# A change to a kernel

A Trainium2 kernel in Tile. Each change is traced through the code before it is run; then its result is given, and at the end why.

## The inputs

From the reference program:

~~~python
D_MODEL = 1024
BATCH = 1
SEQ = 256
DEPTH = 2
D_MIX = D_MODEL
HEAD_DIM = 64
RWKV_WIDTH = D_MIX // 2
RWKV_HEADS = RWKV_WIDTH // HEAD_DIM
MOBA_WIDTH = D_MIX - RWKV_WIDTH
MOBA_HEADS = MOBA_WIDTH // HEAD_DIM
DECAY_LORA = 64
ICLR_LORA = 64
GATE_LORA = 128
RWKV_PROJ = 3 * RWKV_WIDTH + DECAY_LORA + ICLR_LORA + GATE_LORA
MOBA_PROJ = 3 * MOBA_WIDTH
D_PROJ = RWKV_PROJ + MOBA_PROJ
LNX_EPS = 64e-5
MOBA_BLOCK = 256
MOBA_TOPK = 3
MOBA_Q_CHUNK = 16
REL_BUCKETS = 32
REL_MAX_DISTANCE = 1024
MEM_LEN = 256
XATTN_HEADS = 4
XATTN_HEAD_DIM = D_MODEL // XATTN_HEADS
D_FF = ((8 * D_MODEL // 3 + 127) // 128) * 128
FFN_RES_WEIGHT = 0.5
NORM_EPS = 1e-6
kernel_name = "hybrid_rwkv7_moba_macaron"
_drawn_inputs = setup_inputs
def setup_inputs(seed: int = 0) -> dict:
    key = jax.random.key(seed)
    ks = iter(jax.random.split(key, 40))
    f32 = jnp.float32
    def nrm(shape, scale):
        return scale * jax.random.normal(next(ks), shape, f32)
    def dense(fan_in, fan_out):
        return nrm((DEPTH, fan_in, fan_out), fan_in ** -0.5)
    def gain(n):
        return 1.0 + nrm((DEPTH, n), 0.02)
    W = RWKV_WIDTH
    return {
        "x": nrm((BATCH, SEQ, D_MODEL), 1.0),
        "mem": nrm((BATCH, MEM_LEN, D_MODEL), 1.0),
        "rel_bias": nrm((MOBA_HEADS, REL_BUCKETS), 0.5),
        "final_norm_g": 1.0 + nrm((D_MODEL,), 0.02),
        "ffn1_norm_g": gain(D_MODEL),
        "ffn1_w_in": dense(D_MODEL, 2 * D_FF),
        "ffn1_w_out": dense(D_FF, D_MODEL),
        "mix_norm_g": gain(D_MODEL),
        "w_mix_in": dense(D_MODEL, D_PROJ),
        "w_mix_out": dense(D_MIX, D_MODEL),
        "rwkv_mu": jax.random.uniform(next(ks), (DEPTH, RWKV_PROJ), f32),
        "rwkv_w0": jnp.linspace(-6.0, -1.0, W, dtype=f32)[None, :] + nrm((DEPTH, W), 0.1),
        "rwkv_w_up": nrm((DEPTH, DECAY_LORA, W), 0.5 * DECAY_LORA ** -0.5),
        "rwkv_a0": nrm((DEPTH, W), 0.1),
        "rwkv_a_up": dense(ICLR_LORA, W),
        "rwkv_g_up": dense(GATE_LORA, W),
        "rwkv_k_k": 0.85 + nrm((DEPTH, W), 0.02),
        "rwkv_k_a": 1.0 + nrm((DEPTH, W), 0.02),
        "rwkv_r_k": nrm((DEPTH, RWKV_HEADS, HEAD_DIM), 0.1),
        "rwkv_ln_g": gain(W),
        "rwkv_ln_b": nrm((DEPTH, W), 0.02),
        "xattn_norm_g": gain(D_MODEL),
        "mem_norm_g": gain(D_MODEL),
        "xattn_w_q": dense(D_MODEL, D_MODEL),
        "xattn_w_kv": dense(D_MODEL, 2 * D_MODEL),
        "xattn_w_o": dense(D_MODEL, D_MODEL),
        "ffn2_norm_g": gain(D_MODEL),
        "ffn2_w_in": dense(D_MODEL, 2 * D_FF),
        "ffn2_w_out": dense(D_FF, D_MODEL),
    }
def setup_inputs(seed=0):
    import zlib
    import numpy as np
    out = dict(_drawn_inputs(seed))
    spreads = {}
    factors = {'final_norm_g': 3.007,
     'ffn1_norm_g': 4.018,
     'rwkv_w_up': 2.992,
     'rwkv_a0': 2.693,
     'rwkv_k_k': 8.0,
     'rwkv_k_a': 4.998,
     'rwkv_ln_g': 5.605,
     'rwkv_ln_b': 5.243,
     'xattn_norm_g': 8.0,
     'mem_norm_g': 8.0,
     'ffn2_norm_g': 5.361}
    for name, (base, spread) in spreads.items():
        noise = np.random.default_rng([zlib.crc32(name.encode()), seed]).standard_normal(out[name].shape)
        drawn = base * np.exp(spread * noise) if base else spread * noise
        out[name] = jnp.asarray(drawn.astype(out[name].dtype))
    for name, factor in factors.items():
        out[name] = (out[name] * factor).astype(out[name].dtype)
    return out
~~~

## The kernel

This version passes the check below. Parts that the changes do not touch are left out, as marked.

~~~python
import math
from functools import partial
from itertools import islice
from contextlib import ExitStack, nullcontext
import concourse.bass as bass
import concourse.tile as tile
from concourse import mybir
FT = mybir.dt.float32
FR = mybir.dt.float32r
I32 = mybir.dt.int32
AF = mybir.ActivationFunctionType
OP = mybir.AluOpType
AX = mybir.AxisListType
D = 1024
S = 256
L = 2
DFF = 2816
NB = DFF // 256
KT = D // 128
CH = 64
NCH = S // CH
NORM_EPS = 1e-6
LNX_EPS = 64e-5
DECAY_C = math.exp(-0.5)
NEG = -1e30
XA, XBB, XY = 1.3, 0.0, 1.2
XI, XM, XC, XG = 1.0, 2.6, 1.2, 1.0
SQ = 3
AF_, AO = (7, 5), (3, 3)
HN, HM = 2, ("square", "scaled")
CU = {"b": 1, "ffn": 1, "out": 1, "tail": 2, "a": 2, "q": 2, "qk": 1, "v": 1, "w": 1}
RS = -0.5 * (3.0 / 8.0) ** 3
WB = 5
HEAP = {"e": 15, "xn": 4, "kv": 2, "sv": 2, "mo": 6, "ym": 2}
SMALL = {"k1": 6, "k2": 4, "k3": 2, "k4": 4, "n16": 4, "n8": 4, "n1": 6, "nr": 4}
BANKS = {"acc": 4, "tr": 2, "pm": 2}
G_FFN1, G_MIX, G_XA, G_MEM, G_FFN2 = 0, 8, 16, 24, 32
P_MU, P_W0, P_A0, P_KK, P_KA, P_RK, P_LNG, P_LNB = 40, 54, 58, 62, 66, 70, 74, 78
NPAR = 82
C_ID, C_MB, C_MK, C_BO, C_IND, C_SCAN, C_EYE, C_PAR = 0, 128, 256, 384, 512, 514, 770, 1026
NCON = 1028
def body(tc, ctx, I, out):
    nc = tc.nc
    cons = ctx.enter_context(tc.tile_pool(name="cons", bufs=1))
    wp = ctx.enter_context(tc.tile_pool(name="wp", bufs=1))
    hp = ctx.enter_context(tc.tile_pool(name="hp", bufs=1))
    sp = ctx.enter_context(tc.tile_pool(name="sp", bufs=1))
    ps = ctx.enter_context(tc.tile_pool(name="ps", bufs=1, space=bass.MemoryType.PSUM))
    dr = ctx.enter_context(tc.tile_pool(name="dr", bufs=1, space=bass.MemoryType.DRAM))
    V = nc.vector
    A = nc.scalar
    count = [0]
    loads = []
    marks, hold = {}, []
    def nm(p):
        count[0] += 1
        return f"{p}{count[0]}"
    def H(shape, dt=FT, name="h", tag="e"):
        return hp.tile(shape, dt, name=nm(name), tag=tag, bufs=HEAP[tag])
    def SM(shape, dt=FT, name="s", tag="sm"):
        return sp.tile(shape, dt, name=nm(name), tag=tag, bufs=SMALL.get(tag, 8))
    def BANK(tag):
        return ps.tile([128, 512], FT, name=nm(tag), tag=tag, bufs=BANKS[tag])
    def tt(out_, a, b, op):
        return V.tensor_tensor(out=out_, in0=a, in1=b, op=op)
    def stt(out_, a, s, b, op0, op1):
        V.scalar_tensor_tensor(out_, a, s, b, op0=op0, op1=op1)
    def copy(out_, in_, **k):
        return A.activation(out_, in_, AF.Copy, **k)
    def split(hi, lo, src):
        c = copy(hi, src)
        tt(lo, src, hi.bitcast(FT), OP.subtract)
        return c.ins
    def in_two(z):
        return z[:, 0:256], z[:, 256:512]
    def after(ins):
        return tc.issue_after(ins[0]) if ins else nullcontext()
    def mm(o, a, b, start=True, stop=True):
        nc.tensor.matmul(o, a, b, start=start, stop=stop, skip_group_check=True)
    def mm3(o, a, b, first, last):
        mm(o, a[0], b[0], first, False)
        mm(o, a[0], b[1], False, False)
        mm(o, a[1], b[0], False, last)
    def load(src, cuts, heap=False):
        raw = wp.tile([128, 2048], FT, name=nm("raw"), tag="raw", bufs=2)
        loads.append(nc.sync.dma_start(raw, src).ins)
        halves, pieces = [], []
        for i in range(2):
            if heap:
                hi, lo = (H([128, 1024], FR, "wb") for _ in range(2))
            else:
                hi, lo = (wp.tile([128, 1024], FR, name=nm(t), tag=t, bufs=WB) for t in ("whi", "wlo"))
# ... lines 93 to 98 left out
    def unit(src, cuts, heap=False, behind=()):
        halves, pieces = preload.pop() if preload else load(src, cuts, heap)
        with ExitStack() as st:
            if hold and hold.pop():
                for m in HM:
                    st.enter_context(tc.issue_after(marks[m]))
            for i, z in enumerate(pieces):
                with after(behind if 2 * i >= len(pieces) else []):
                    split(*z)
        return halves
    def rsqrt(v, n, tag):
        r = SM([128, n], name="rs", tag=tag)
        t = SM([128, n], name="rt", tag=tag)
        V.tensor_scalar(r.bitcast(I32), v.bitcast(I32), -0.5, float(0x5F3759DF), op0=OP.mult, op1=OP.add)
        def square():
            if n == 1:
                stt(t, r, v, r, OP.mult, OP.mult)
            else:
                tt(t, r, r, OP.mult)
                tt(t, t, v, OP.mult)
        square()
        stt(t, t, -10.0 / 3.0, t, OP.add, OP.mult)
        stt(r, t, 5.0, r, OP.add, OP.mult)
        square()
        stt(r, t, -3.0 * (8.0 / 3.0) ** 2, r, OP.add, OP.mult)
        return r
    x = [cons.tile([128, D], FT, name=f"x{t}") for t in range(2)]
    con = cons.tile([128, NCON], FT, name="con")
    par = cons.tile([128, L, NPAR], FT, name="par")
    nc.scalar.dma_start(par[:, 0, 0:8], I["params"][:, 0, 0:8])
    ident = con[:, C_ID:C_ID + 128]
    omu = cons.tile([128, L, 14], FT, name="omu")
    aux = cons.tile([128, L, 12], FT, name="aux")
    def constants(i):
        with tc.issue_after(loads[-1]):
            c = slice(128 + 225 * i, 353 + 225 * i)
            nc.sync.dma_start(con[:, c], I["consts"][:, c])
    def aux_params():
        with tc.issue_after(loads[-1]):
            nc.sync.dma_start(par[:, 0, 8:NPAR], I["params"][:, 0, 8:NPAR])
            nc.sync.dma_start(par[:, 1, :], I["params"][:, 1, :])
        V.tensor_scalar(omu, par[:, :, P_MU:P_MU + 14], -1.0, 1.0, op0=OP.mult, op1=OP.add)
        V.tensor_scalar(aux[:, :, 0:4], par[:, :, P_KK:P_KK + 4], -RS, None, op0=OP.mult)
        V.tensor_scalar(aux[:, :, 4:8], par[:, :, P_KA:P_KA + 4], -1.0, None, op0=OP.mult)
        V.tensor_scalar(aux[:, :, 8:12], par[:, :, P_LNG:P_LNG + 4], RS, None, op0=OP.mult)
    def norm_rows(xt):
        ss = SM([128, 2], name="ss", tag="n2")
        for n in range(2):
            junk = SM([128, 512], name="junk", tag="k2")
            marks["square"] = A.activation(junk, xt[:, n * 512:(n + 1) * 512], AF.Square, scale=1.0 / 32.0,
                                           accum_out=ss[:, n:n + 1]).ins
        v = SM([128, 1], name="v", tag="n1")
        V.tensor_scalar(v, ss[:, 0:1], ss[:, 1:2], NORM_EPS, op0=OP.add, op1=OP.add)
        return rsqrt(v, 1, "n1")
    def spread(rs):
        p = BANK("tr")
        for t, r in enumerate(rs):
            rb = SM([128, 128], name="rb", tag="k1")
            V.tensor_scalar(rb, r.to_broadcast([128, 128]), RS, None, op0=OP.mult)
            nc.tensor.transpose(p[:, t * 128:(t + 1) * 128], rb, ident)
        rT = H([128, S], name="rT", tag="mo")
        copy(rT, p[:, 0:S])
        return rT
    def norm_T(xt, t, put):
        r = norm_rows(xt)
        for n in range(2):
            xs = SM([128, 512], name="xs", tag="k2")
            marks["scaled"] = V.tensor_scalar(xs, xt[:, n * 512:(n + 1) * 512], r, RS, op0=OP.mult,
                                              op1=OP.mult).ins
            p = BANK("tr").rearrange("p (k t) -> p k t", k=4)
            for k in range(4):
                nc.tensor.transpose(p[:, k, :], xs[:, k * 128:(k + 1) * 128], ident)
            put(n, p)
    def XT(tag="xn"):
        return [H([128, 2, 2, S], FR, "xt", tag) for _ in range(4)]
    def tok(xT, k, t):
        return tuple(xT[k // 2][:, k % 2, i, t * 128:(t + 1) * 128] for i in range(2))
    def feat(xT, k):
        return tuple(xT[k // 2][:, k % 2, i, :] for i in range(2))
    def put_pair(xT, j, src):
        split(xT[j][:, :, 0, :], xT[j][:, :, 1, :], src)
    def normed(g):
        xT = []
        def do(t, pieces=()):
# ... lines 183 to 185 left out
            def put(n, p):
                for k in range(4):
                    kk = 4 * n + k
                    hi, lo = tok(xT, kk, t)
                    with after(last[-1:]):
                        c = copy(hi, p[:, k, :], scale=g[:, kk:kk + 1]).ins
                    stt(lo, p[:, k, :], g[:, kk:kk + 1], hi.bitcast(FT), OP.mult, OP.subtract)
                    if pieces:
                        with after([c]):
                            last.append(split(*pieces[kk]))
            norm_T(x[t], t, put)
            return last
        return xT, do
    def proj_b(xT, ws):
        ws = [tuple(a.rearrange("p (k n) -> p k n", k=2) for a in h) for h in ws]
        acc = []
        for t in range(2):
            acc.append(BANK("acc"))
            for k in range(KT):
                mm3(acc[t], tok(xT, k, t), tuple(a[:, k % 2, :] for a in ws[k // 2]),
                    k == 0, k == KT - 1)
            yield acc[t]
    ready = []
    def ahead(src, u):
        if u == 0:
            ready.clear()
        ready.extend(unit(src[u], CU["b"], True))
    def col_a(acc, xT, w):
        w = tuple(a.rearrange("p (k m) -> p k m", k=KT) for a in w)
        for k in range(KT):
            mm3(acc, tuple(a[:, k, :] for a in w), feat(xT, k), k == 0, k == KT - 1)
    def proj_a(xT, src, cuts):
        acc = BANK("acc").rearrange("p (c t) -> p c t", c=2)
        for c, w in enumerate(unit(src, cuts)):
            col_a(acc[:, c, :], xT, w)
        return acc
    def proj_out(lhs, src, nk, scale, post, following=None, split_tail=False):
        acc = [[BANK("acc") for _ in range(2)] for _ in range(2)]
        nu = nk // 2
        def do(w, k, t, n):
            mm3(acc[t][n], lhs(k, t), tuple(a[:, n * 512:(n + 1) * 512] for a in w),
                k == 0, k == nk - 1)
# ... lines 228 to 239 left out
        for t in range(2):
# ... lines 241 to 244 left out
            for n in range(2):
# ... lines 246 to 250 left out
                else:
                    tt(xs, acc[t][n], xs, OP.add)
            post(t)
            if t and following is not None:
                hold[:] = [1] * HN
            yield
    def run(gen):
        for _ in gen:
            pass
    def ffn(xT, w_in, w_out, post, following, early=None, first=None, scale=None):
        early = early or {}
        hT = [None] * (DFF // 256)
        def put_h(j, i, p):
            if hT[j] is None:
                hT[j] = H([128, 2, 2, S], FR, "hT")
            split(hT[j][:, i, 0, :], hT[j][:, i, 1, :], p)
        p = BANK("tr").rearrange("p (k t) -> p k t", k=2)
        for t, acc in enumerate(first or proj_b(xT, ready)):
            h = SM([128, 256], name="h", tag="k1")
            A.activation(h, acc[:, 0:256], AF.Silu, **({"scale": scale[0][t]} if scale else {}))
            tt(h, acc[:, 256:512], h, OP.mult)
            for k in range(2):
                nc.tensor.transpose(p[:, k, t * 128:(t + 1) * 128], h[:, k * 128:(k + 1) * 128], ident)
        hT[0] = H([128, 2, 2, S], FR, "hT")
        put_pair(hT, 0, p)
# ... lines 276 to 300 left out
        mems.extend(H([128, 4, S], name="memT", tag="sv") for _ in range(2))
# ... lines 302 to 323 left out
    def mem_load(l):
        if l == 0:
            return mems
        m = [H([128, 4, S], name="memT", tag="sv") for _ in range(2)]
        for n in range(2):
            nc.gpsimd.dma_start(m[n].rearrange("p c t -> p (c t)"), scr_mem[n])
        return m
    def mem_operand(m):
        mT = XT()
        for j in range(4):
            src = m[j // 2][:, 2 * (j % 2):2 * (j % 2) + 2, :]
            copy(mT[j][:, :, 0, :], src)
            marks["memory" if j else "first"] = tt(mT[j][:, :, 1, :], src, mT[j][:, :, 0, :].bitcast(FT), OP.subtract).ins
        return mT
    def xattn(l, xT, kTf, vx, post, following):
# ... lines 339 to 345 left out
        P_ = {}
        def scores(h):
            put_pair(qT, h, proj_a(xT, I["w_q"][l, h], CU["q"]))
            s = BANK("pm").rearrange("p (t m) -> p t m", t=2)
            for t in range(2):
                for k in range(2):
                    mm3(s[:, t, :], tok(qT, 2 * h + k, t), feat(kT, 2 * h + k), k == 0, k == 1)
            m = SM([128, 2], name="m", tag="n2")
            V.tensor_reduce(m, s, axis=AX.X, op=OP.max)
            V.tensor_scalar(m, m, -1.0 / 16.0, None, op0=OP.mult)
            e = SM([128, 2, S], name="e", tag="k2")
# ... lines 357 to 364 left out
        def mixv(h):
            e = P_[h]
            p = BANK("tr").rearrange("p (k t) -> p k t", k=2)
            for t in range(2):
                for k in range(2):
                    nc.tensor.transpose(p[:, k, t * 128:(t + 1) * 128],
                                        e[:, t, k * 128:(k + 1) * 128], ident)
            pT = tuple(SM([128, 2, S], FR, name="pT", tag="k2") for _ in range(2))
            split(pT[0], pT[1], p)
            o = BANK("pm").rearrange("p (c t) -> p c t", c=2)
            for c in range(2):
                for k in range(2):
# ... lines 377 to 382 left out
        for h in range(4):
            scores(h)
            if h:
                mixv(h - 1)
        og = proj_out(lambda k, t: tok(oT, k, t), I["w_o"][l], KT, None, post, following)
        next(og)
        mixv(3)
        run(og)
    scr_t = dr.tile([8, 384], FT, name="scr_t")
    scr_b = dr.tile([128, 8 * 384], FT, name="scr_b")
    table = []
    def bias_load():
        oh = SM([32, S], name="oh", tag="k2")
        rel = SM([32, 8], name="rel", tag="n16")
        table.extend((rel, oh))
        with tc.issue_after(loads[-1]):
            nc.sync.dma_start(oh, I["onehot"])
            nc.sync.dma_start(rel, I["rel_t"])
    def moba_bias():
        rel, oh = table
        u = SM([8, 384], name="u", tag="k2")
        V.memset(u[:, 256:384], NEG)
        p = BANK("pm")
        mm(p[0:8, 0:S], rel, oh)
        copy(u[:, 0:S], p[0:8, 0:S], scale=8.0)
        nc.gpsimd.dma_start(scr_t, u)
    def bias_copies(i):
        t = scr_t[:, :]
        with tc.issue_after(loads[-1]):
            nc.gpsimd.dma_start(scr_b[16 * i:16 * i + 16],
                                bass.AP(tensor=t.tensor, offset=t.offset, ap=[[0, 16], [1, 8 * 384]]))
    def moba(qT, kT, v, yT):
        scr = scr_b[:, :]
        cols = (slice(0, 128), slice(128, 384))
        probs, pTs = {}, {}
        def load_bias(p):
            if p < 4:
                bias[p] = SM([128, 2, S], name="bp", tag="k3")
                nc.gpsimd.dma_start(bias[p], bass.AP(
                    tensor=scr.tensor, offset=scr.offset + 2 * p * 384 + 127,
                    ap=[[8 * 384 - 1, 128], [384, 2], [1, S]]))
        bias = {}
        load_bias(0)
        yield 0.0
        def scores(p):
            load_bias(p + 1)
            s = [BANK("acc") for _ in range(2)]
            for t in range(2):
                for e in range(2):
                    r = half(e)
                    mm(s[e][:, cols[t]], qT[p // 2][r, p % 2, t * 128:(t + 1) * 128],
                       kT[p // 2][r, p % 2, 0:(t + 1) * 128])
            probs[p] = []
# ... lines 436 to 448 left out
        def turned(p):
            lg = probs.pop(p)
            q = [BANK("acc")[:, 0:384].rearrange("p (k t) -> p k t", k=3) for _ in range(2)]
            for e in range(2):
                for k in range(3):
                    nc.tensor.transpose(q[e][:, k, :], lg[e][:, k * 128:(k + 1) * 128], ident)
            pT = [SM([128, 3, 128], name="mpT", tag="k4") for _ in range(2)]
            for e in range(2):
                copy(pT[1 - e], q[1 - e])
            pTs[p] = pT
        def values(p):
            pT = pTs.pop(p)
            o = BANK("acc")
            for t in range(2):
                for k in range(t + 1):
                    for e in range(2):
                        h = 2 * p + e
                        mm(o[half(e), t * 128:(t + 1) * 128], v[k][:, h * 64:h * 64 + 64],
                           pT[e][:, t + k, :], k == 0, k == t)
            split(yT[0][:, p, :], yT[1][:, p, :], o[:, 0:S])
        scores(0)
        yield 1.0
        for p in range(4):
            if p < 3:
                scores(p + 1)
                yield 1.0
            turned(p)
            yield 0.7
            values(p)
            yield 1.0
    scr_mem = dr.tile([2, 128, D], FT, name="scr_mem")
    UA = cons.tile([128, 16, 32], FT, name="UA")
    nc.gpsimd.memset(UA, 0.0)
    def half(e):
        return slice(e * 64, e * 64 + 64)
    def rwkv(l, xT, yT):
        P = lambda c, p: par[:, l, c + p:c + p + 1]
        X = lambda c, p: aux[:, l, c + p:c + p + 1]
        f2 = lambda z: z.rearrange("p c t -> p (c t)")
        ch = lambda z: z.rearrange("p c (n t) -> p c n t", n=NCH)
        ups = H([128, 1024], name="ups")
        nc.gpsimd.dma_start(ups, I["ups"][l])
        def shifted(u, dst):
            acc = proj_a(xT, I["w_mixa"][l, u], CU["a"])
            for c in range(2):
                ct = 2 * u + c
                copy(dst[:, c, :], acc[:, c, :], scale=omu[:, l, ct:ct + 1])
                stt(dst[:, c, 1:S], acc[:, c, 0:S - 1], P(P_MU, ct), dst[:, c, 1:S], OP.mult, OP.add)
        wa = SM([128, 2, S], name="wa", tag="k2")
        shifted(0, wa)
        A.activation(wa[0:64, 0, :], wa[0:64, 0, :], AF.Tanh)
        A.activation(wa[:, 1, :], wa[:, 1, :], AF.Sigmoid)
        k, r, v = (H([128, 4, S], name="rkv") for _ in range(3))
        shifted(1, k[:, 0:2])
        sg, a, g, G1 = (H([128, 4, S], name=n) for n in ("sg", "a", "g", "G1"))
        low = [[BANK(tag).rearrange("p (c t) -> p c t", c=2) for _ in range(2)] for tag in ("pm", "tr")]
        for p in range(4):
            for which in range(2):
                rr = half(which)
                mm(low[p // 2][which][:, p % 2, :], ups[rr, p * 128:(p + 1) * 128], wa[rr, 0, :])
        for p in range(4):
            for which in range(2):
                A.activation((sg, a)[which][:, p, :], low[p // 2][which][:, p % 2, :], AF.Sigmoid,
                             bias=P((P_W0, P_A0)[which], p))
        for j in range(2):
            ac = BANK("acc").rearrange("p (c t) -> p c t", c=2)
            for c in range(2):
                p = 2 * j + c
                mm(ac[:, c, :], ups[:, 512 + p * 128:512 + (p + 1) * 128], wa[:, 1, :])
            for c in range(2):
                V.tensor_scalar(G1[:, 2 * j + c, :], ac[:, c, :], X(8, 2 * j + c), None, op0=OP.mult)
            copy(g[:, 2 * j:2 * j + 2, :], ac)
        shifted(2, k[:, 2:4])
        kk = H([128, 4, S], name="kk")
        sq = H([128, 4, S], name="sq")
        for p in range(4):
            V.tensor_scalar(kk[:, p, :], k[:, p, :], X(0, p), None, op0=OP.mult)
        A.activation(sq, kk, AF.Square, scale=1.0 / RS)
        Lc = H([128, 4, S], name="Lc")
        for p in range(4):
            V.tensor_tensor_scan(Lc[:, p, :], con[:, C_SCAN:C_SCAN + S], sg[:, p, :], 0.0,
                                 op0=OP.mult, op1=OP.add)
        G = H([128, 4, S], name="G")
        A.activation(G, Lc, AF.Exp, scale=-DECAY_C)
        Gi = H([128, 4, S], name="Gi")
        A.activation(Gi, Lc, AF.Exp, scale=DECAY_C)
        shifted(3, r[:, 0:2])
        pn = BANK("pm")
        for t in range(2):
            for p in range(4):
                mm(pn[:, t * 8 + 2 * p:t * 8 + 2 * p + 2], sq[:, p, t * 128:(t + 1) * 128],
                   con[:, C_IND:C_IND + 2])
        nv = SM([128, 16], name="nv", tag="n16")
        V.tensor_scalar(nv, pn[:, 0:16], 1e-24, None, op0=OP.max)
        rn = rsqrt(nv, 16, "n16")
        rb = H([128, 16, 64], name="rb")
        V.tensor_copy(rb, rn[:, :, None].to_broadcast([128, 16, 64]))
        km = H([128, 4, S], name="km")
        for p in range(4):
            A.activation(km[:, p, :], a[:, p, :], AF.Identity, bias=X(4, p), scale=P(P_KA, p))
        stt(f2(km), f2(km), 1.0, f2(k), OP.add, OP.mult)
        shifted(4, r[:, 2:4])
        for j in range(2):
            nb = BANK("tr").rearrange("p (c t) -> p c t", c=2)
            for c in range(2):
                for t in range(2):
                    s0 = t * 8 + 2 * (2 * j + c)
                    nc.tensor.transpose(nb[:, c, t * 128:(t + 1) * 128], rb[:, s0:s0 + 2, :], ident)
            tt(kk[:, 2 * j:2 * j + 2, :], nb, kk[:, 2 * j:2 * j + 2, :], OP.mult)
        stt(f2(a), f2(a), -1.0, f2(kk), OP.mult, OP.mult)
        shifted(5, v[:, 0:2])
        shifted(6, v[:, 2:4])
        pv = lambda z, cp: ch(z)[:, :, 2 * cp:2 * cp + 2, :].rearrange("p c n t -> p n c t")
        uc = lambda e: slice(e * 64, e * 64 + 64)
        dc = lambda e: slice((1 - e) * 64, (1 - e) * 64 + 64)
        BK = [H([128, 2, 4, 128], name="BK") for _ in range(2)]
        for cp in range(2):
            tt(BK[cp][:, :, :, 0:64], pv(a, cp), pv(Gi, cp), OP.mult)
            tt(BK[cp][:, :, :, 64:128], pv(km, cp), pv(Gi, cp), OP.mult)
        BV = km
        for p in range(4):
            stt(BV[:, p, :], r[:, p, :], P(P_RK, p), km[:, p, :], OP.mult, OP.mult)
        ZL = [[None, None] for _ in range(2)]
        for cp in range(2):
            two = lambda z: ch(z)[:, :, 2 * cp:2 * cp + 2, :]
            tt(two(kk)[:, :, :, 1:64], two(kk)[:, :, :, 1:64], two(G)[:, :, :, 0:63], OP.mult)
            tt(two(r), two(r), two(G), OP.mult)
            for e in range(2):
                hs = half(e)
                ZL[e][cp] = H([128, 2, 4, 128], name="ZL")
                copy(ZL[e][cp][hs, :, :, uc(e)], pv(kk, cp)[hs])
                copy(ZL[e][cp][hs, :, :, dc(e)], pv(r, cp)[hs])
        yield XA
        yield XBB
        XB = [H([128, 2, 4, 128], name="XB") for _ in range(2)]
        BT = [H([128, 2, 4, 128], name="BT") for _ in range(2)]
        quads = [slice(32 * b, 32 * b + 32) for b in range(4)]
        UD = SM([128, 16, 4, 4, 2], name="UD", tag="k2")
        for c in range(NCH):
            cp, cc = divmod(c, 2)
            pxs = [BANK(("pm", "tr")[cc]).rearrange("p (c t) -> p c t", c=4) for _ in range(2)]
            for p in range(4):
                for e in range(2):
                    hs = half(e)
                    for i in range(2):
                        mm(pxs[i][half(e ^ i), p, :], BK[cp][hs, cc, p, half(i)], ZL[e][cp][hs, cc, p, :])
            tt(XB[cp][:, cc], pxs[0], con[:, None, C_MB:C_MB + 128].to_broadcast([128, 4, 128]), OP.mult)
            for e in range(2):
                ho = half(1 - e)
                tt(ZL[e][cp][ho, cc], pxs[1][ho], con[ho, None, C_MK:C_MK + 128].to_broadcast([64, 4, 128]),
                   OP.mult)
            yield 2 * XY
            if cc:
                for b in range(4):
                    c0 = (b // 2) * 64 + (b % 2) * 32
                    z = XB[cp][quads[b], :, :, c0:c0 + 32]
                    copy(UD[quads[b], :, 2 * cp:2 * cp + 2].rearrange("p i n c b -> p (n c) b i"),
                         z.rearrange("p n c (b i) -> p (n c) b i", b=2))
                    r16 = slice(32 * b, 32 * b + 16)
                    nc.gpsimd.tensor_copy(UA[r16, cp * 8:cp * 8 + 8, 16:32],
                                          z[0:16, :, :, 16:32].rearrange("p n c t -> p (n c) t"))
        yield None
        UT = SM([128, 16, 2, 16], name="UT", tag="k2")
        V.transpose(UT.rearrange("p i b j -> p (i b j)"), UD.rearrange("p i n c b -> p (i n c b)"))
        both = SM([128, 512], name="both", tag="k2")
        ub, mb = (z.rearrange("p (a b) -> p a b", a=16) for z in in_two(both))
        ud, md = (z.rearrange("p (x r) -> p x r", x=2)[:, :, c:c + 128].rearrange(
            "p x (a b) -> p x a b", a=8)[:, :, :, c:c + 8] for z, c in ((both[:, 0:272], 0), (both[:, 240:512], 8)))
        par2 = [con[:, C_PAR + i:C_PAR + i + 1] for i in range(2)]
        ubT = ub.rearrange("p i j -> p j i")
        V.tensor_scalar(ubT, UT[:, :, 0, :], par2[0], None, op0=OP.mult)
        stt(ubT, UT[:, :, 1, :], par2[1], ubT, OP.mult, OP.add)
        nc.gpsimd.tensor_copy(mb, con[:, C_EYE:C_EYE + 256].rearrange("p (a b) -> p a b", a=16))
        for c in range(NCH):
            cp, cc = divmod(c, 2)
            pb = BANK(("tr", "pm")[cc]).rearrange("p (c t) -> p c t", c=4)
            for p in range(4):
                nc.tensor.transpose(pb[:, p, :], BK[cp][:, cc, p, :], ident)
            copy(BT[cp][:, cc, :, 0:64], pb[:, :, 0:64])
            for e in range(2):
                copy(BT[cp][half(1 - e), cc, :, 64:128], pb[half(e), :, 64:128])
        for i in range(6, -1, -1):
            n = 7 - i
            if n == 1:
                V.tensor_copy(md[:, :, 7, 6], ud[:, :, 6, 7])
                continue
            pr = SM([128, 2, n, n], name="pr", tag="k1")
            with after([marks["memory"]] if n == 2 else []):
                tt(pr, md[:, :, i + 1:8, i + 1:8],
                   ud[:, :, i, None, i + 1:8].to_broadcast([128, 2, n, n]), OP.mult)
            V.tensor_reduce(md[:, :, i + 1:8, i], pr, axis=AX.X, op=OP.add)
            yield 2 * XI
        lo, hi = slice(0, 8), slice(8, 16)
        pr = SM([128, 8, 8, 8], name="pr", tag="k2")
        um2 = SM([128, 8, 8], name="um2", tag="k1")
        tt(pr, mb[:, hi, None, hi].to_broadcast([128, 8, 8, 8]),
           ub[:, None, lo, hi].to_broadcast([128, 8, 8, 8]), OP.mult)
        V.tensor_reduce(um2, pr, axis=AX.X, op=OP.add)
        yield 2 * XI
        pr = SM([128, 8, 8, 8], name="pr", tag="k2")
        tt(pr, um2[:, :, None, :].to_broadcast([128, 8, 8, 8]),
           mb[:, lo, lo].rearrange("p l c -> p c l")[:, None, :, :].to_broadcast([128, 8, 8, 8]), OP.mult)
        V.tensor_reduce(mb[:, hi, lo], pr, axis=AX.X, op=OP.add)
        M, W2 = (SM([128, 16, 32], name=n, tag="k2") for n in ("M", "W2"))
        for z, zz in ((mb.rearrange("p a b -> p b a"), M), (mb, W2)):
            ex = SM([128, 16, 2, 16], name="ex", tag="k2")
            for b in range(2):
                V.tensor_scalar(ex[:, :, b, :], z, par2[b], None, op0=OP.mult)
            marks["inverse"] = V.transpose(zz.rearrange("p n (b i) -> p i n b", b=2), ex.rearrange("p i b j -> p (i b j)")).ins
        W = H([128, 16, 64], name="W")
        for e in range(2):
            nc.gpsimd.memset(W[e * 64 + 32:e * 64 + 64, :, 0:32], 0.0)
        SV = []
        pvt = []
        def values(c):
            if c >= NCH:
                return
            sv = H([128, 4, 2, 2, 64], name="SV", tag="sv")
            t, f = divmod(c, 2)
            if f == 0:
                pvt[:] = [BANK("tr").rearrange("p (c t) -> p c t", c=4)]
                for p in range(4):
                    nc.tensor.transpose(pvt[0][:, p, :], v[:, p, t * 128:(t + 1) * 128], ident)
            for e in range(2):
                copy(sv[half(1 - e), :, e, :, :],
                     pvt[0][half(f), :, None, e * 64:e * 64 + 64].to_broadcast([64, 4, 2, 64]))
            SV.append(sv)
        values(0)
        for e in range(2):
            nc.gpsimd.memset(SV[0][half(e), :, e, 0, :], 0.0)
        hq = [slice(e * 64, e * 64 + 32) for e in range(2)]
        hr = [slice(e * 64 + 32, e * 64 + 64) for e in range(2)]
        def inverse(cp):
            ix = slice(cp * 8, cp * 8 + 8)
            at = lambda i: cp * 8 + i
            T1, TB = (SM([128, 8, 32], name=n, tag="k1") for n in ("T1", "TB"))
            p1 = BANK("tr")[:, 0:256].rearrange("p (c t) -> p c t", c=8)
            for i in range(8):
                for q in quads:
                    mm(p1[q, i, :], UA[q, at(i), :], M[q, at(i), :])
            copy(T1, p1)
            yield XM
            p2, p3 = (z.rearrange("p (c t) -> p c t", c=8) for z in in_two(BANK("tr")))
            for i in range(8):
                for q in hq:
                    mm(p3[q, i, :], W2[q, at(i), :], T1[q, i, :])
            for q in hq:
                tt(M[q, ix, :], p3[q], M[q, ix, :], OP.add)
            yield XM / 2
            for i in range(8):
                for q in quads:
                    mm(p2[q, i, :], T1[q, i, :], W2[q, at(i), :])
            for z, c in ((hr, slice(32, 64)), (hq, slice(0, 32))):
                for q in z:
                    tt(W[q, ix, c], p2[q], W2[q, ix, :], OP.add)
            yield XM / 2
            p4 = BANK("tr")[:, 0:256].rearrange("p (c t) -> p c t", c=8)
            for i in range(8):
                for e in range(2):
                    mm(p4[hr[e], i, :], XB[cp][hq[e], i // 4, i % 4, e * 64 + 32:e * 64 + 64],
                       M[hq[e], at(i), :])
            for e in range(2):
                copy(TB[hr[e]], p4[hr[e]])
            yield XM
            p5 = BANK("tr")[:, 0:256].rearrange("p (c t) -> p c t", c=8)
            for i in range(8):
                for e in range(2):
                    mm(p5[hq[e], i, :], TB[hr[e], i, :], W[hr[e], at(i), 32:64])
            for e in range(2):
                copy(W[hq[e], ix, 32:64], p5[hq[e]])
# ... lines 719 to 722 left out
        for j in range(2):
            pb = BANK("pm").rearrange("p (c t) -> p c t", c=2)
            for c in range(2):
                mm(pb[:, c, :], con[:, C_BO:C_BO + 128], BV[:, 2 * j + c, :])
            tt(BV[:, 2 * j:2 * j + 2, :], pb, v[:, 2 * j:2 * j + 2, :], OP.mult)
        for p in range(4):
            stt(BV[:, p, :], BV[:, p, :], P(P_LNB, p), g[:, p, :], OP.add, OP.mult)
# ... lines 730 to 732 left out
        def chunk(c):
            cp, cc = divmod(c, 2)
            pz = BANK("pm").rearrange("p (c e t) -> p c e t", c=4, e=2)
            sv = SV[c]
            def from_state(part):
                for p in range(4):
                    for e in range(2):
                        o = half(e ^ part)
                        mm(pz[o, p, part, :], ZL[e][cp][:, cc, p, o], sv[:, p, e, 0, :], part == 0 and p == 0,
                           False)
            from_state(0)
            R = SM([128, 4, 64], name="R", tag="k1")
# ... lines 745 to 747 left out
            yield XC
            pa = BANK("pm").rearrange("p (s c t) -> p s c t", s=2, c=4)
            for p in range(4):
                for e in range(2):
                    mm(pa[half(e), 0, p, :], W[half(e), c * 4 + p, :], R[half(e), p, :])
            copy(sv[half(0), :, 0, 1, :], pa[half(0), 0])
            V.tensor_copy(sv[half(1), :, 1, 1, :], pa[half(1), 0])
            yield XC
            from_state(1)
            if c < NCH - 1:
                for p in range(4):
                    for e in range(2):
                        mm(pa[half(e), 1, p, :], BT[cp][:, cc, p, half(e)], sv[:, p, e, 1, :])
                ge = ch(G)[:, :, c, 63:64].to_broadcast([128, 4, 64])
                st = SM([128, 4, 64], name="st", tag="k1") if c else None
                for e in range(2):
                    hs = half(e)
                    src = pa[hs, 1]
                    if c:
                        tt(st[hs], src, sv[hs, :, e, 0, :], OP.add)
                        src = st[hs]
                    tt(SV[c + 1][hs, :, e, 0, :], src, ge[hs], OP.mult)
# ... lines 770 to 808 left out
    def mix(l, xT, post):
# ... lines 810 to 830 left out
        def lhs(k, t):
            if k < 4:
                return tuple(a[:, k, t * 128:(t + 1) * 128] for a in ym)
            return tuple(a[:, k - 4, :] for a in yr[t])
        og = proj_out(lhs, I["w_mixo"][l], KT, None, post, split_tail=True)
        def pieces(xT, src, dst):
            acc = BANK("acc").rearrange("p (c t) -> p c t", c=2)
            for c, w in enumerate(unit(src, CU["qk"])):
                col_a(acc[:, c, :], xT, w)
                if c:
                    copy(dst, acc)
                yield 2.6
# ... lines 843 to 846 left out
        def early():
            for j in range(2):
                for i, z in enumerate((q, k)):
                    yield from pieces(xT, I["w_mixa"][l, 7 + 2 * i + j], z[j])
        def late(mT):
            kT.extend(H([128, 4, S], name="kT", tag="kv") for _ in range(2))
            for u in range(4):
                yield from pieces(mT, I["w_k"][l, u], kT[u // 2][:, 2 * (u % 2):2 * (u % 2) + 2, :])
        def others(mT):
            yield from v_block(mT, 0)
            ks = late(mT)
            yield from islice(ks, 4)
            for i, w in enumerate(att):
                yield w
                if i in (2, 5, 8, 10):
                    yield from islice(ks, 1)
            yield from ks
            for _ in islice(og, 2):
                yield 5.2
# ... lines 866 to 878 left out
        run(og)
        return kT, (v, lambda: run(v_block(mT, 1)))
    norms = [(l, g) for l in range(L) for g in (G_FFN1, G_MIX, G_XA, G_FFN2)]
    ops = [normed(par[:, l, g:g + 8]) for l, g in norms]
    def last(t):
        r = norm_rows(x[t])
        o = H([128, D], name="o")
        for n in range(2):
            s = slice(n * 512, (n + 1) * 512)
            tt(o[:, s], x[t][:, s], gf[:, s], OP.mult)
        for n in range(2):
            s = slice(n * 512, (n + 1) * 512)
            if n:
                copy(o[:, s], o[:, s], scale=r)
# ... lines 893 to 897 left out
    def start():
        warm, lut = (SM([128, 128], name=n, tag="k3") for n in ("warm", "lut"))
        V.memset(warm, 0.0)
        nc.gpsimd.memset(lut[:, 0:1], 0.0)
        A.activation(lut[:, 0:1], lut[:, 0:1], AF.Silu)
        pw = BANK("pm")
        for _ in range(8):
            mm(pw[:, 0:128], warm, warm)
        g = par[:, 0, G_FFN1:G_FFN1 + 8]
        first = []
# ... lines 908 to 914 left out
        raw = wp.tile([128, 2048], FT, name=nm("raw"), tag="raw", bufs=2)[:, 0:1536]
# ... lines 916 to 918 left out
        for t in range(2):
            nc.sync.dma_start(x[t], I["x"][t])
        nc.scalar.dma_start(con[:, C_ID:C_ID + 128], I["consts"][:, C_ID:C_ID + 128])
        acc = [BANK("acc") for _ in range(2)]
        for k in range(KT):
            if k % 2 == 0:
                w = [wp.tile([128, 2, 512], FR, name=nm(t), tag=t, bufs=WB) for t in ("whi", "wlo")]
# ... lines 926 to 931 left out
            for i, j in ((0, 0), (1, 0), (0, 1)):
                for t in range(2):
                    mm(acc[t], tok(xT0, k, t)[i], b[j], k == 0 and i + j == 0, k == KT - 1 and j == 1)
        r = [norm_rows(x[t]) for t in range(2)]
        rT = spread(r)
# ... lines 937 to 951 left out
    gf = None
    for l in range(L):
        xT = [o[0] for o in ops[4 * l:4 * l + 4]]
        post = [o[1] for o in ops[4 * l + 1:4 * l + 5]]
        ffn(xT[0] if l else xT0, I["w_f1i"][l], I["w_f1o"][l], post[0], I["w_mixb"][l],
            *(() if l else (early, first, scale)))
        kT, vx = mix(l, xT[1], post[1])
        xattn(l, xT[2], kT, vx, post[2], I["w_f2i"][l])
        if l == L - 1:
            gf = H([128, D], name="gf")
            nc.gpsimd.dma_start(gf, bass.AP(tensor=I["gfin"].tensor, offset=I["gfin"].offset,
                                            ap=[[0, 128], [1, D]]))
            V.tensor_scalar(gf, gf, RS, None, op0=OP.mult)
        ffn(xT[3], I["w_f2i"][l], I["w_f2o"][l], post[3], I["w_f1i"][l + 1] if l < L - 1 else None)
def _consts(np):
    c = np.zeros((128, NCON), np.float32)
    c[:, C_ID:C_ID + 128] = np.eye(128, dtype=np.float32)
    s, t = np.arange(64)[:, None], np.arange(64)[None, :]
    strict, incl = (s < t).astype(np.float32), (s <= t).astype(np.float32)
    even, odd = np.concatenate([strict, incl], 1), np.concatenate([incl, strict], 1)
    c[0:64, C_MB:C_MB + 128], c[64:128, C_MB:C_MB + 128] = even, odd
    c[0:64, C_MK:C_MK + 128], c[64:128, C_MK:C_MK + 128] = odd, even
    for e in range(2):
        c[e * 64:e * 64 + 64, C_BO + e * 64:C_BO + e * 64 + 64] = 1.0
        c[e * 64:e * 64 + 64, C_IND + e] = 1.0
    c[:, C_SCAN:C_SCAN + S] = (np.arange(S) % CH != 0).astype(np.float32)
    for e in range(2):
        c[e::2, C_PAR + e] = 1.0
    c[:, C_EYE:C_EYE + 256] = np.eye(16, dtype=np.float32).reshape(1, 256)
    return c
def _onehot(np):
    n = np.arange(255, -1, -1)
    nf = np.maximum(n, 1).astype(np.float32)
    large = 16 + (np.log(nf / np.float32(16)) / np.float32(math.log(64.0)) * np.float32(16)).astype(np.int32)
    b = np.where(n < 16, n, np.minimum(large, 31))
    return (np.arange(32)[:, None] == b[None, :]).astype(np.float32)
def _layout(np, z):
    z = {k: np.asarray(v) for k, v in z.items()}
    def k_rows(w, kt, n):
        l, k, _ = w.shape
        return np.ascontiguousarray(
            w.reshape(l, k // (128 * kt), kt, 128, n).transpose(0, 1, 3, 2, 4)).reshape(l, -1, 128, kt * n)
    def col_pairs(w):
        l, _, n = w.shape
        return np.ascontiguousarray(
            w.reshape(l, KT, 128, n // 256, 2, 128).transpose(0, 3, 2, 4, 1, 5)).reshape(l, n // 256, 128, 2048)
    def blocks(w):
        l, _, n = w.shape
        w = w.reshape(l, 2, 4, 128, n // 512, 512).transpose(0, 4, 1, 3, 2, 5)
        return np.ascontiguousarray(w).reshape(l, n // 256, 128, 2048)
    def gate_up(w):
        g, u = w[:, :, :DFF], w[:, :, DFF:]
        first = blocks(np.concatenate([g[:, :, :256], u[:, :, :256]], 2))
        rest = np.stack([g[:, :, 256:].reshape(L, D, -1, 128), u[:, :, 256:].reshape(L, D, -1, 128)], 3)
        return np.concatenate([first, col_pairs(rest.reshape(L, D, -1))], 1)
    def first_block(x, w):
        w = np.concatenate([w[:, :256], w[:, DFF:DFF + 256]], 1).reshape(KT, 128, 512).transpose(1, 0, 2)
        return np.ascontiguousarray(np.concatenate([w, x.reshape(S, KT, 128).transpose(2, 1, 0)], 2))
    wi = z["w_mix_in"]
    W = 512
# ... lines 1012 to 1017 left out
    def cols(a):
        return a.reshape(L, -1, 128).transpose(0, 2, 1)
    mu = z["rwkv_mu"]
    mu = np.concatenate([mu[:, 3 * W:], mu[:, W:2 * W], mu[:, 0:W], mu[:, 2 * W:3 * W]], 1)
# ... lines 1022 to 1026 left out
    return {
        "x": z["x"].reshape(2, 128, D),
        "first": first_block(z["x"], z["ffn1_w_in"][0]),
        "mem": z["mem"].reshape(2, 128, D),
        "memt": np.ascontiguousarray(z["mem"].reshape(S, KT, 128).transpose(2, 1, 0)),
        "rel_t": np.ascontiguousarray(z["rel_bias"].T),
        "gfin": z["final_norm_g"],
# ... lines 1034 to 1049 left out
def kernel(**inputs):
# ... lines 1051 to 1055 left out
    I = {k[3:-5]: nc.dram_tensor(k, a.shape, mybir.dt.from_np(a.dtype), kind="ExternalInput").ap()
         for k, a in arrays.items()}
    out = nc.dram_tensor("out_0_dram", (1, S, D), FT, kind="ExternalOutput").ap()
# ... lines 1059 to 1064 left out
~~~

## The check

Each version is built for the chip and then run in the instruction-level simulator with its race detector on. The run must end, and the outputs must be finite and agree with the reference within bounds. A version can fail by a data race, a semaphore race, a deadlock, NaN or inf, wrong values, a read of memory that it has not written, or a refusal by the build. The simulator fills memory that was never written with NaN and refuses most reads of bytes that still belong to an earlier tile. Tile gives a tile its slot at its first write; tiles of one tag take their slots in the order in which the code first writes them, while other ready work may be reordered; a deadlock over slots is found when the kernel is built.

## Change 1, to the kernel above

~~~diff
--- before.py
+++ after.py
@@ -37,8 +37,8 @@
 G_FFN1, G_MIX, G_XA, G_MEM, G_FFN2 = 0, 8, 16, 24, 32
 P_MU, P_W0, P_A0, P_KK, P_KA, P_RK, P_LNG, P_LNB = 40, 54, 58, 62, 66, 70, 74, 78
 NPAR = 82
-C_ID, C_MB, C_MK, C_BO, C_IND, C_SCAN, C_EYE, C_PAR = 0, 128, 256, 384, 512, 514, 770, 1026
-NCON = 1028
+C_ID, C_MB, C_MK, C_BO, C_IND, C_SCAN, C_HB, C_HM, C_PAR = 0, 128, 256, 384, 512, 640, 896, 1024, 1028
+NCON = 1030
 def body(tc, ctx, I, out):
     nc = tc.nc
     cons = ctx.enter_context(tc.tile_pool(name="cons", bufs=1))
@@ -131,7 +131,7 @@
     aux = cons.tile([128, L, 12], FT, name="aux")
     def constants(i):
         with tc.issue_after(loads[-1]):
-            c = slice(128 + 225 * i, 353 + 225 * i)
+            c = slice(128 + 226 * i, min(354 + 226 * i, NCON))
             nc.sync.dma_start(con[:, c], I["consts"][:, c])
     def aux_params():
         with tc.issue_after(loads[-1]):
@@ -486,6 +486,8 @@
         X = lambda c, p: aux[:, l, c + p:c + p + 1]
         f2 = lambda z: z.rearrange("p c t -> p (c t)")
         ch = lambda z: z.rearrange("p c (n t) -> p c n t", n=NCH)
+        pv = lambda z, cp: ch(z)[:, :, 2 * cp:2 * cp + 2, :].rearrange("p c n t -> p n c t")
+        quads = [slice(32 * b, 32 * b + 32) for b in range(4)]
         ups = H([128, 1024], name="ups")
         nc.gpsimd.dma_start(ups, I["ups"][l])
         def shifted(u, dst):
@@ -534,31 +536,29 @@
         A.activation(Gi, Lc, AF.Exp, scale=DECAY_C)
         shifted(3, r[:, 0:2])
         pn = BANK("pm")
-        for t in range(2):
-            for p in range(4):
-                mm(pn[:, t * 8 + 2 * p:t * 8 + 2 * p + 2], sq[:, p, t * 128:(t + 1) * 128],
-                   con[:, C_IND:C_IND + 2])
-        nv = SM([128, 16], name="nv", tag="n16")
-        V.tensor_scalar(nv, pn[:, 0:16], 1e-24, None, op0=OP.max)
-        rn = rsqrt(nv, 16, "n16")
-        rb = H([128, 16, 64], name="rb")
-        V.tensor_copy(rb, rn[:, :, None].to_broadcast([128, 16, 64]))
+        for p in range(4):
+            for n in range(NCH):
+                mm(pn[quads[n], 0:64], con[:, C_IND + 32 * p:C_IND + 32 * p + 32], sq[:, p, n * 64:n * 64 + 64],
+                   p == 0, p == 3)
+        nv = SM([128, 64], name="nv", tag="k1")
+        V.tensor_scalar(nv, pn[:, 0:64], 1e-24, None, op0=OP.max)
+        rn = rsqrt(nv, 64, "k1")
+        rh = SM([128, 4, 64], name="rh", tag="k1")
+        tt(rh, rn[:, None, :].to_broadcast([128, 4, 64]),
+           con[:, C_HM:C_HM + 4, None].to_broadcast([128, 4, 64]), OP.mult)
         km = H([128, 4, S], name="km")
         for p in range(4):
             A.activation(km[:, p, :], a[:, p, :], AF.Identity, bias=X(4, p), scale=P(P_KA, p))
         stt(f2(km), f2(km), 1.0, f2(k), OP.add, OP.mult)
         shifted(4, r[:, 2:4])
-        for j in range(2):
-            nb = BANK("tr").rearrange("p (c t) -> p c t", c=2)
-            for c in range(2):
-                for t in range(2):
-                    s0 = t * 8 + 2 * (2 * j + c)
-                    nc.tensor.transpose(nb[:, c, t * 128:(t + 1) * 128], rb[:, s0:s0 + 2, :], ident)
-            tt(kk[:, 2 * j:2 * j + 2, :], nb, kk[:, 2 * j:2 * j + 2, :], OP.mult)
+        nb = [BANK(("tr", "pm")[n % 2])[:, 0:256].rearrange("p (c t) -> p c t", c=4) for n in range(NCH)]
+        for n in range(NCH):
+            mm(nb[n], con[quads[n], C_HB:C_HB + 128], rh[quads[n]])
+        for n in range(NCH):
+            tt(ch(kk)[:, :, n, :], nb[n], ch(kk)[:, :, n, :], OP.mult)
         stt(f2(a), f2(a), -1.0, f2(kk), OP.mult, OP.mult)
         shifted(5, v[:, 0:2])
         shifted(6, v[:, 2:4])
-        pv = lambda z, cp: ch(z)[:, :, 2 * cp:2 * cp + 2, :].rearrange("p c n t -> p n c t")
         uc = lambda e: slice(e * 64, e * 64 + 64)
         dc = lambda e: slice((1 - e) * 64, (1 - e) * 64 + 64)
         BK = [H([128, 2, 4, 128], name="BK") for _ in range(2)]
@@ -582,7 +582,6 @@
         yield XBB
         XB = [H([128, 2, 4, 128], name="XB") for _ in range(2)]
         BT = [H([128, 2, 4, 128], name="BT") for _ in range(2)]
-        quads = [slice(32 * b, 32 * b + 32) for b in range(4)]
         UD = SM([128, 16, 4, 4, 2], name="UD", tag="k2")
         for c in range(NCH):
             cp, cc = divmod(c, 2)
@@ -618,7 +617,8 @@
         ubT = ub.rearrange("p i j -> p j i")
         V.tensor_scalar(ubT, UT[:, :, 0, :], par2[0], None, op0=OP.mult)
         stt(ubT, UT[:, :, 1, :], par2[1], ubT, OP.mult, OP.add)
-        nc.gpsimd.tensor_copy(mb, con[:, C_EYE:C_EYE + 256].rearrange("p (a b) -> p a b", a=16))
+        nc.gpsimd.memset(both[:, 256:512], 0.0)
+        nc.gpsimd.memset(both[:, 256:512:17], 1.0)
         for c in range(NCH):
             cp, cc = divmod(c, 2)
             pb = BANK(("tr", "pm")[cc]).rearrange("p (c t) -> p c t", c=4)
@@ -973,11 +973,13 @@
     c[0:64, C_MK:C_MK + 128], c[64:128, C_MK:C_MK + 128] = odd, even
     for e in range(2):
         c[e * 64:e * 64 + 64, C_BO + e * 64:C_BO + e * 64 + 64] = 1.0
-        c[e * 64:e * 64 + 64, C_IND + e] = 1.0
+        for p in range(4):
+            c[e * 64:e * 64 + 64, C_IND + 32 * p + 2 * p + e] = 1.0
+            c[2 * p + e::32, C_HB + e * 64:C_HB + e * 64 + 64] = 1.0
+            c[2 * p + e::32, C_HM + p] = 1.0
     c[:, C_SCAN:C_SCAN + S] = (np.arange(S) % CH != 0).astype(np.float32)
     for e in range(2):
         c[e::2, C_PAR + e] = 1.0
-    c[:, C_EYE:C_EYE + 256] = np.eye(16, dtype=np.float32).reshape(1, 256)
     return c
 def _onehot(np):
     n = np.arange(255, -1, -1)
~~~

### Trace

1. Hunks in order.
 - Constant columns: `C_IND` grows from 2 to 128 columns, `C_SCAN` moves to 640, `C_EYE` goes, `C_HB` (896) and `C_HM` (1024) come, `C_PAR` is 1028, `NCON` 1030.
 - `constants(i)`: pieces of 226 columns, clipped at `NCON`.
 - `pv` and `quads` are defined at the top of `rwkv`; their later definitions go.
 - Norm of `kk`: `pn` now holds 64 columns on four quadrants; `nv`, the `rsqrt` tiles and `rh` use tag `k1`; heap tile `rb` goes; eight transposes become four matmuls into two `tr` and two `pm` banks; four multiplies replace two.
 - `mb`: a copy of `C_EYE` becomes two GpSimd memsets on `both`.
 - `_consts`: fills the new columns.

2. Column map. 512+128=640, +256=896, +128=1024, +4=1028, +2=1030. No overlap and no gap. `con` grows from 4112 to 4120 bytes per partition, which is negligible. Every printed user goes through names; `C_EYE` has no printed user left.

3. Are all columns loaded? Column 0:128 comes from the `C_ID` DMA in `start`. Pieces: i=0 128:354, i=1 354:580, i=2 580:806, i=3 806:min(1032,1030)=1030. The old pieces ended at 128+225·4=1028, so four calls covered the old width and four cover the new one. Source and destination share `c`, and `I["consts"]` takes its shape from the array.

4. Is piece 3 written before its first read? `C_HB`, `C_HM` and the end of `C_SCAN` (806:896) now lie in piece 3 and are read in the part of `rwkv` before `yield XA`. Before the change that part read only columns up to 770, none of them in piece 3. The calls of `constants` are in left-out lines. What is printed: layer 0 calls `ffn(..., early, first, scale)` before `mix`, and `constants` queues behind `loads[-1]`, a weight load, like `aux_params`, whose `omu` and `aux` the same part of `rwkv` reads at once. The printed lines show no call after `mix`. This stays a small open risk, not a finding.

5. Contents of the new columns, p=0, e=0: rows 0:64 of column 512 are 1. p=3, e=1: rows 64:128 of column 512+96+7=615 are 1. So block p has ones only in columns 2p and 2p+1. `c[2 * p + e::32, ...]` sets rows 2p+e, +32, +64, +96: `C_HB` columns of half e, and `C_HM` column p. Rows 8 to 31 of each quadrant stay 0.

6. The sum matmuls. Stationary operand [128,32], moving `sq[:, p, n*64:n*64+64]` [128,64], output `pn[quads[n], 0:64]` [32,64]: legal shapes, output starts 0, 32, 64, 96. p=0, n=0 writes row 0 = sum over half 0 of head pair 0, row 1 = half 1, other rows 0. p=2 adds rows 4 and 5. After p=3 the row 32n+2p+e holds the norm of head 2p+e for tokens of chunk n.

7. Do the four interleaved groups in one bank clear each other? `p == 0` starts quadrant n, then quadrant n+1 starts before n continues. The Trainium skill's PSUM page states that the zero region is the bank times the quadrants the matmul writes, and that groups in different quadrants of one bank are independent. Each output fills its 32 partitions exactly, so no bit spills. All use all 128 rows, so there is only one row tile. `pn[:, 0:64]` is written on all 128 partitions; the read is defined.

8. Rows 8 to 31 hold 0. Does the inverse root blow up there? `nv` floors at 1e-24; `r` starts near 1e12, `r*r` near 1e24, times v near 1. The last value is about 1e12/|RS|, some 4e13, finite in fp32. `rh` multiplies it by `C_HM`=0, giving 0, not NaN. For row 32n+2p+e, `rh[., c, t]` is `rn` when c=p, otherwise 0.

9. Operand forms of `rh`: `rn[:, None, :]` and `con[:, C_HM:C_HM + 4, None]` both broadcast to [128,4,64]; both start at partition 0, in one quadrant, so the two-SBUF-input hang condition does not arise.

10. Tag `k1`: live are `nv`, `r`, `t`, `rh`, four of six slots. The largest is `rh`, 256 words, the same as `T1` or `R`; the slot does not grow. Code order of first writes is `nv`, `r`, `t`, `rh`, each depending on the one before. Nothing between `rh` and its matmuls (`km`, `shifted(4)`) takes `k1` in the printed lines. Tag `e` loses a tile, which only eases it.

11. The spreading matmuls: `con[quads[n], C_HB:C_HB + 128]` is [32,128], `rh[quads[n]]` [32,256], output 256 columns in one bank. Row m in half e, block c: only partition 2c+e contributes, giving `rn[32n+2c+e, t]`. `ch(kk)[:, :, n, :]` is [128,4,64] over the same c and t, so each token meets its own norm. Factor scaling `RS` and `sq` are unchanged.

12. Row tiles. n=0..3 run on row tiles 0, 32, 64, 96 and may overlap. The PSUM page warns that different row tiles may not write one bank at the same time. `BANK(("tr", "pm")[n % 2])` makes four separate tiles, all four live before the first multiply, so they occupy four distinct banks. Closed by that list.

13. Slots: can two `tr` and two `pm` tiles at once deadlock? `pn` holds one `pm` slot, but `nv` reads it before `rh` exists, and the matmuls need `rh`. Earlier in the same part, `low` already takes two `pm` and two `tr` tiles, so likely no tile from before is keeping a slot past this region. The multiplies wait only on matmuls and `kk`. No cycle.

14. The multiply has one PSUM input and works in place at identical addresses. Together n=0..3 cover all 256 tokens; `a` is then formed from the whole `kk`.

15. `mb`: `both[:, 256:512:17]` names 256, 273, ..., 511, sixteen elements at 17·i, the diagonal of 16×16. A count of ceil(256/17)=16 follows NumPy indexing, which the access pattern offers as step and count. Both memsets are on GpSimd in SBUF, where each core owns the same partitions in both, and the second overlaps the first so Tile orders it. Readers through `md` and `mb` come later in code and are tracked. The former copy was equally free of the `ub` writes.

16. Moved names: `pv` uses `ch`, defined just above; `quads` precedes its first use and serves `inverse` by closure. Loop names `p` and `n` hide nothing used later.

17. Weighing. No fault was found. The riskiest new access is the four row-tiled matmuls, closed by the separate `nb` banks; next come the piece 3 load, whose calls are unseen, and the stepped slice. The forecast is that the version passes.

Verdict before the run: it passes the check (chance of passing: 88 in 100).

### Result

The version passed the check.

## Why change 1 passed

A near version failed with a data race:

~~~text
PsumBankConflict: PSUM bank conflict (core 0): PE WRITE(tr429_2498) and the earlier PE WRITE(tr429_2498) both use PSUM bank 7, partitions 0-31, and nothing orders them: the earlier instruction is PE instruction #1302 and engine PE is only synchronized with PE instructions through #1253. PSUM collision: two Tensor Engine matmuls from different row tiles (stationary operands at SBUF partitions 0 and 32, tiling mode 32x128) write the same PSUM bank quadrant (partitions 0-127 and 0-127) without ordering. The PE array runs different row tiles of one tiling mode concurrently; on trn2 this is NRT error 1004 (PSUM_COLLISION) at 4 or more fp32 columns per matmul and silently wrong sums at 1-2 columns [cut]
~~~

From that version to this one:

~~~diff
--- before.py
+++ after.py
@@ -132,5 +132,5 @@
     def constants(i):
         with tc.issue_after(loads[-1]):
-            c = slice(128 + 225 * i, 353 + 225 * i)
+            c = slice(128 + 226 * i, min(354 + 226 * i, NCON))
             nc.sync.dma_start(con[:, c], I["consts"][:, c])
     def aux_params():
@@ -552,9 +552,9 @@
         stt(f2(km), f2(km), 1.0, f2(k), OP.add, OP.mult)
         shifted(4, r[:, 2:4])
-        nb = [BANK("tr").rearrange("p (n c t) -> p n c t", n=2, c=4) for _ in range(2)]
+        nb = [BANK(("tr", "pm")[n % 2])[:, 0:256].rearrange("p (c t) -> p c t", c=4) for n in range(NCH)]
         for n in range(NCH):
-            mm(nb[n // 2][:, n % 2], con[quads[n], C_HB:C_HB + 128], rh[quads[n]])
-        for cp in range(2):
-            tt(pv(kk, cp), nb[cp], pv(kk, cp), OP.mult)
+            mm(nb[n], con[quads[n], C_HB:C_HB + 128], rh[quads[n]])
+        for n in range(NCH):
+            tt(ch(kk)[:, :, n, :], nb[n], ch(kk)[:, :, n, :], OP.mult)
         stt(f2(a), f2(a), -1.0, f2(kk), OP.mult, OP.mult)
         shifted(5, v[:, 0:2])
~~~

The place most likely to break is the spreading matmul, `mm(nb[n], con[quads[n], C_HB:C_HB + 128], rh[quads[n]])`. Its stationary operand starts at partition 0, 32, 64 or 96, so the four matmuls sit in four row tiles. Each writes all 128 output partitions.

The rule comes from the PSUM page and from the message. Row tiles of one tiling mode run concurrently, and two of them may not write one bank quadrant unordered.

`nb = [BANK(("tr", "pm")[n % 2])[:, 0:256]... for n in range(NCH)]` gives each chunk its own tile: two of the two `tr` slots, two of the two `pm` slots, so four banks. `pn` has released its `pm` slot by then, because `nv` reads it and `rh` is derived from `nv`.

The near version made two `tr` tiles and wrote `nb[n // 2][:, n % 2]`, so n=0 and n=1 shared one tile in disjoint columns. The message shows that pair: both writes on `tr429_2498`, bank 7, stationary operands at partitions 0 and 32, mode 32x128. Disjoint columns do not help.

The sums in `pn` do share one bank, but each uses all 128 rows and its own output quadrant.

On a chip. No chip run of this version is shown, and a pass in the simulator leaves that open.

The trace in hindsight. The forecast was right. Step 12 decided it: it named the row-tile rule and closed it with four live tiles on four banks, which is exactly where the near version failed. Recounted: 806:1030 for the last piece, 615, sixteen diagonal elements, four of six `k1` slots.

Steps 3 and 4 rested on left-out calls of `constants`; the pass settles that the new columns arrive before they are read. Step 13's slot argument was partly inference and is settled for the build. The stepped memset is settled too.

With 225-column pieces four calls would end at 1028 and leave `C_PAR` at 1028:1030 unloaded; the near version stopped at the bank conflict, so this is not run.

To carry over. When transposes are replaced by matmuls whose stationary operands start at different 32-partition offsets, check that matmuls in different row tiles of one tiling mode do not write one PSUM bank quadrant unordered; disjoint columns of one bank quadrant are not enough.
